# A change to a kernel

A Trainium2 kernel in raw Bass. Each change is traced through the code before it is run; then its result is given, and at the end why.

## The inputs

From the reference program:

~~~python
D_MODEL = 1024
BATCH = 1
SEQ = 256
DEPTH = 2
EPS = 1e-6
ROPE_THETA = 10000.0
D_FF = 2816
GDN_HEADS = 4
GDN_DK = 128
GDN_DV = 128
GDN_CONV = 4
GDN_CHUNK = 64
RET_HEADS = 4
RET_DK = 64
RET_DV = 128
RET_CHUNK = 64
DIL_HEADS = 4
DIL_DH = 128
DIL_PATTERNS = ((128, 1), (512, 4), (2048, 16))
DIFF_HEADS = 4
DIFF_DK = 64
DIFF_DV = 128
Q_BLOCK = 128
GDN_QK_W = GDN_HEADS * GDN_DK
GDN_V_W = GDN_HEADS * GDN_DV
GDN_CONV_W = 2 * GDN_QK_W + GDN_V_W
RET_QK_W = RET_HEADS * RET_DK
RET_V_W = RET_HEADS * RET_DV
IN0_SPLITS = (GDN_CONV_W, GDN_V_W, GDN_HEADS, GDN_HEADS, RET_QK_W, RET_QK_W, RET_V_W, RET_V_W)
IN0_W = sum(IN0_SPLITS)
MIX0_W = GDN_V_W + RET_V_W
DIL_W = DIL_HEADS * DIL_DH
DIFF_QK_W = DIFF_HEADS * 2 * DIFF_DK
DIFF_V_W = DIFF_HEADS * DIFF_DV
IN1_SPLITS = (DIL_W, DIL_W, DIL_W, DIFF_QK_W, DIFF_QK_W, DIFF_V_W)
IN1_W = sum(IN1_SPLITS)
MIX1_W = DIL_W + DIFF_V_W
MEM_LEN = 256
GROUP_WIDTH = D_MODEL // 2
D_MIX = 3 * GROUP_WIDTH
MOBA_HEAD_DIM = 64
def setup_inputs(seed=0):
    out = dict(first_inputs(seed))
    for name, value in second_inputs(seed + 1).items():
        if name != "x":
            out[name + "_2"] = value
    return out
def setup_inputs(seed=0):
    import zlib
    import numpy as np
    out = dict(_drawn_inputs(seed))
    spreads = {}
    factors = {'l0_ffn1_norm': 3.757,
     'l0_gdn_norm': 5.034,
     'l0_ffn2_norm': 6.21,
     'l1_ffn1_norm': 6.699,
     'l1_mix_norm': 3.939,
     'l1_lambda_q1': 5.287,
     'l1_lambda_k1': 7.792,
     'l1_lambda_q2': 4.146,
     'l1_lambda_k2': 7.163,
     'l1_diff_norm': 6.354,
     'l1_ffn2_norm': 8.0,
     'norm_g_2': 4.076,
     'moba_q_norm_2': 8.0,
     'moba_k_norm_2': 8.0,
     'hgrn_lb_logits_2': 3.26,
     'hgrn_o_norm_2': 6.318,
     'mem_norm_g_2': 8.0,
     'mem_q_norm_2': 8.0,
     'mem_k_norm_2': 8.0}
    for name, (base, spread) in spreads.items():
        noise = np.random.default_rng([zlib.crc32(name.encode()), seed]).standard_normal(out[name].shape)
        drawn = base * np.exp(spread * noise) if base else spread * noise
        out[name] = jnp.asarray(drawn.astype(out[name].dtype))
    for name, factor in factors.items():
        out[name] = (out[name] * factor).astype(out[name].dtype)
    return out
~~~

## The kernel

This version passes the check below. Parts that the changes do not touch are left out, as marked.

~~~python
import math
from contextlib import ExitStack
import numpy as np
import concourse.bass as bass
from concourse import mybir
F32 = mybir.dt.float32
F32R = mybir.dt.float32r
I32 = mybir.dt.int32
U32 = mybir.dt.uint32
ALU = mybir.AluOpType
ACT = mybir.ActivationFunctionType
AX = mybir.AxisListType.X
P = 128
SEQ = 256
# ... lines 15 to 46 left out
def tables():
# ... lines 48 to 59 left out
    def rope(dim):
# ... lines 61 to 75 left out
    cos64, sin64 = rope(64)
    cos128, sin128 = rope(128)
# ... lines 78 to 82 left out
    keep = np.ones((P, SEQ), f)
# ... lines 84 to 90 left out
    sets = [
        [("ident", np.eye(P)), ("ones", np.ones((P, P))), ("ones64", part // 64 == free // 64),
         ("eps", np.full((P, 1), EPS)), ("one", np.ones((P, 1)))],
# ... lines 94 to 101 left out
    arrays, places = [], []
    for s in sets:
# ... lines 104 to 108 left out
        places.append(where)
    return arrays, places
# ... lines 111 to 117 left out
def rounds(steps, units):
    return [[(engine, kind, (units[r - lag],)) for engine, kind, lag in steps if 0 <= r - lag < len(units)]
            for r in range(len(units) + max(lag for _, _, lag in steps))]
def lagged(steps, units):
    return sum(rounds(steps, units), [])
def merge(*chains):
    return [sum((c[i] for c in chains if i < len(c)), []) for i in range(max(map(len, chains)))]
def weave(chain, pieces, places):
    out, rest = [], []
    pieces = sorted(zip(places, range(len(pieces)), pieces))
# ... lines 128 to 140 left out
NORM_COLS = [("pe", "cn_sum", 1), ("act", "cn_sq", 0), ("act", "cn_rstd", 1), ("dve", "cn_use", 1)]
# ... lines 142 to 144 left out
ROPE = [("pe", "swap", 0), ("dve", "rope", 0)]
NORM_ROPE = NORM_COLS + [("pe", "swap", 2), ("dve", "rope", 2)]
def next_gain(tag):
    i = GAINS.index(tag) + 1
    if tag == "mix0":
        return []
    return [("pool", "load", ("gain_" + GAINS[i],))] if i < len(GAINS) else []
def norm_steps(tag):
    out = []
    before = RESIDUALS.get(tag) if tag != "pre1" else None
    for t in range(TILES):
        out += [("dve", "residual", (before, t))] if before else []
        out += [("act", "sumsq", (tag, t)), ("act", "rstd", (tag, t))]
    for t in range(TILES):
        for half in range(2):
            out += [(e, k, (tag, t, half)) for e, k in (("dve", "scale"), ("pe", "turn_x"))]
    for t in range(TILES):
        for half in range(2):
            out += [("act", "x_hi", (tag, t, half)), ("dve", "x_lo", (tag, t, half))]
    if before:
        out += [("dve", "split_lo", (LATE[before][0] - 1,))]
    for n in range(*LATE.get(before, (0, 0))):
        out += [("act", "split_hi", (n,)), ("dve", "split_lo", (n,))]
    return out + next_gain(tag)
def panel_steps(name, extra=None, start=0, stop=None):
    return sum(panel_list(name, extra, start, stop), [])
def panel_list(name, extra=None, start=0, stop=None):
    all_ = []
    for k in range(start, N_OF[name] if stop is None else stop):
        out = []
        all_.append(out)
        n = BASE[name] + k
        out.append(("pe", "panel", (name, k)))
        if not name.startswith("out"):
            out.append(("act", "evacuate", (name, k)))
        late = LATE.get(name, (0, 0))
        if n + SLOTS < PANELS and not late[0] <= n + SLOTS < late[1]:
            out += splits(n + SLOTS)[:1 if n + SLOTS == late[0] - 1 else 2]
        out += (extra or {}).get(k, [])
    return all_
def ffn_tail(f):
    return [("pe", "ffn_down", (f, UPS - 2)), ("act", "split_hi", (BASE[f"ffn{f}"] + N_OF["ffn0"] + 1,)), ("pe", "ffn_down", (f, UPS - 1))]
def ffn_steps(f):
    return norm_steps(f"ffn{f}") + [(e, "ffn", (f,)) for e in ("pe", "act", "dve")]
def delta_rounds():
    both = lambda *steps: [(e, k, (*a, t)) for t in range(TILES) for e, k, *a in steps]
    out = [[("act", "softplus", ()), ("dve", "g", ())]]
    out += merge([[("pe", "cumsum", ())], [("dve", "gc", ())] + both(("dve", "gap"), ("act", "decay")), both(("dve", "decay_mask"))],
                 rounds(NORM_COLS, [("dq", 0), ("dq", 1), ("dk", 0), ("dk", 1)]))
    out += [[("dve", "q_decayed", ()), ("pe", "turn_v", (0,)), ("pe", "turn_v", (1,)), ("dve", "v_beta", (0,)), ("dve", "v_beta", (1,)),
             ("pe", "turn_k", ()), ("dve", "k_decayed", ())],
            both(("pe", "kq"), ("dve", "qk_decay")),
            both(("pe", "kk"), ("dve", "a_low")) + [("act", "silu", ("in0", 9)), ("act", "logs", ())], both(("pe", "turn_a"), ("dve", "base16")),
            both(("pe", "pow2"), ("act", "pow2_n"), ("dve", "pow2_a")), both(("pe", "pow4"), ("act", "pow4_n"), ("dve", "pow4_a")),
            both(("pe", "pow8"), ("act", "pow8_a"), ("dve", "pow8_m")), both(("pe", "pow16"), ("dve", "pow16_m")),
            both(("pe", "turn_m"), ("act", "t_rows"), ("pool", "corner", 0))]
    for s in range(3):
        out += [both(("pe", "double_y", s), ("act", "y", s)),
                both(("pe", "double", s), ("dve", "doubled", s), *([("pool", "corner", s + 1)] if s < 2 else []))]
    return out
def delta_end():
    return [[("pe", "u", (0,)), ("act", "v_new", (0,))], [("pe", "state", ()), ("act", "state_copy", ())],
            [("pe", "from_state", ()), ("dve", "v_less", ())], [("pe", "u", (1,)), ("act", "v_new", (1,))],
            [("pe", "delta_out", (0,))]] + merge([[("pe", "delta_out", (1,))]], rounds(NORM_COLS, [("do", 0), ("do", 1)]))
def retention_rounds():
    return (rounds(ROPE, [("r64", 0), ("r64", 1)])
            + rounds([("pe", "ret_out", 1), ("pe", "ret_scores", 0), ("dve", "ret_decay", 0)], [0, 1, 2, 3])
            + rounds(NORM_COLS, [("ro", 0), ("ro", 1)]))
def hgrn_rounds(l):
    out = [[("dve", "f_abs", (l,)), ("act", "f_ln", (l,))], [("dve", "f_log", (l,))]]
    if l:
        out += [[("act", "f_ln2", (l,)), ("dve", "f_log2", (l,))]]
    out += [[("act", "k_gate", (l,)), ("dve", "cum_f", (l,))], [("pe", "diagonal", (l,)), ("dve", "diagonal_in", (l,))]]
    ahead = len(out)
    for r in range(8 + 2):
        out.append([(e, k, (l, v)) for e, k, v in
                    [("dve", "gap_f", r), ("act", "decay_f", r), ("dve", "q_level", r - 1), ("pool", "k_level", r - 1),
                     ("pe", "level", r - 2), ("dve", "level_in", r - 2)] if 0 <= v < 8])
    return out + [[("pe", "hgrn_out", (l, g)) for g in (0, 1)]], ahead
def last_mixer(l):
    hgrn, ahead = hgrn_rounds(l)
# ... lines 226 to 232 stand in the diff
              [[]] * (h + 11) + [[("dve", "gate_out", ((f"moba{l}", g),)) for g in (0, 1)]],
              [[]] * h + rounds(ATTEND, [(f"moba{l}", i) for i in range(8)] + [(f"matt{l}", i) for i in range(4)]),
              [[]] * (h + 13) + [y_splits(l, 0), y_splits(l, 2)]]
    if l == 0:
# ... lines 237 to 243 stand in the diff
    return [("act", "y_hi", (l, b)), ("dve", "y_lo", (l, b))]
def splits(*ns):
    return [(e, k, (n,)) for n in ns for e, k in (("act", "split_hi"), ("dve", "split_lo"))]
def mem_norm(l):
    tag = f"mem{l}"
    return [("pool", "load", (tag,))] + [("act", k, (tag, t)) for t in (0, 1) for k in ("sumsq", "rstd")] + \
        [(e, k, (tag, t, half)) for t in (0, 1) for half in (0, 1) for e, k in (("dve", "scale"), ("pe", "turn_x"))] + next_gain(tag)
def split_rows(tag):
    return [s for t in (0, 1) for half in (0, 1) for s in (("act", "x_hi", (tag, t, half)), ("dve", "x_lo", (tag, t, half)))]
def order():
    out = [("sp", "load", (x,)) for x in ("x", "gain_ffn0", "const", "small")]
    out += [("pool", "zero", ()), ("pool", "load", ("tab1",)), ("act", "logs", ())]
    i = norm_steps("ffn0").index(("act", "x_hi", ("ffn0", 0, 0)))
    out += norm_steps("ffn0")[:i] + splits(0) + norm_steps("ffn0")[i:] + splits(1, 2)
    out += [("act", "wab_hi", ()), ("dve", "wab_lo", ())] + ffn_steps(0)[-3:] + ffn_tail(0)
    out += norm_steps("mix0")
    for p, (product, evacuate, *late) in enumerate(panel_list("in0", None, 0, 6)):
        out += [product, evacuate, ("act", "tap", (p,)), ("dve", "conv", (p,))] + [("act", "conv_silu", (p - 1,))][:p] + late
        if p == 0:
            out += [("pe", "ab_mm", ())]
    out += [("act", "conv_silu", (5,)), ("act", "logs", ()), ("act", "ab_exp", ()), ("dve", "ab", ())]
    out += weave(delta_rounds(), halves(panel_list("in0", None, 6)), [0, 0, 0, 1, 2, 3, 4, 5, 5, 8, 10, 12, 14, 16, 18, 20])
    out += sum(merge(delta_end(), retention_rounds()), [])
    out += [("pool", "load", ("gain_ffn1",)), ("pool", "load", ("tab2",))] + panel_steps("out0")
    out += ffn_steps(1) + ffn_tail(1) + ffn_steps(2) + ffn_tail(2) + norm_steps("mix1") + [("dve", "lam_mul", ())]
    out += panel_steps("in1", {0: [("pe", "lam_sum", ())], 1: [("act", "lam_exp", ()), ("dve", "lam", ())]}, 0, 4)
    out += weave(rounds(ROPE, [("r64b", g) for g in (0, 2, 1, 3)]), panel_list("in1", None, 4, 8), range(4))
    ropes = [[(e, k, (("r128", g),)) for g in pair for e, k, _ in ROPE] for pair in ((0, 2), (1, 3))]
    heads = rounds(ATTEND_TWO, [("dif", h) for h in range(4)] + [("dil", h) for h in range(4)])
    pair = lambda *steps: [(e, k, (("fo", g),)) for e, k in steps for g in (0, 1)]
    norms = [pair(("act", "cn_sq")), pair(("pe", "cn_sum"), ("act", "cn_rstd"), ("dve", "cn_use"))]
    out += weave(merge(ropes, heads, [[]] * 7 + norms, [[]] * 9 + [[("dve", "gate_out", (("dil", 0),))]]),
                 halves(panel_list("in1", None, 8)), [0, 0, 1, 1, 2, 3, 4, 5])
    out += [("dve", "gate_out", (("dil", 1),))]
    out += [("pool", "load", ("tab3",)), ("pool", "load", ("pos",))] + panel_steps("out1")
    out += ffn_steps(3) + mem_norm(0)[:5]
    product, *late, last = ffn_tail(3)
    out += mem_norm(0)[5:] + [product] + late + split_rows("mem0") + [last]
    first, *others = panel_list("mem0")
    for t in range(TILES):
        out += [("dve", "residual", ("ffn3", t)), ("act", "sumsq", ("final", t)), ("act", "rstd", ("final", t))]
    out += [("dve", "scale", ("final", t, half)) for t in (0, 1) for half in (0, 1)] + next_gain("final")
    out += [("dve", "split_lo", (LATE["ffn3"][0] - 1,))] + splits(*range(*LATE["ffn3"])) + first
    out += [("act", k, ("pre0", t)) for t in (0, 1) for k in ("sumsq", "rstd")]
    for l in range(2):
        out += others[0] + others[1]
        out += [("dve", "scale", (f"pre{l}", t, half)) for t in (0, 1) for half in (0, 1)] + next_gain(f"pre{l}")
        out += others[2] + [("pe", "turn_x", (f"pre{l}", t, half)) for t in (0, 1) for half in (0, 1)] + split_rows(f"pre{l}")
        angles = {1: [("dve", "angle", ())], 3: [("act", "sines", ())]} if l == 0 else None
        out += panel_steps(f"in2_{l}", angles, 0, 4) + [("act", "logs", ())] + last_mixer(l)
        if l == 0:
            turns = [("pe", "turn_x", ("mem1", t, half)) for t in (0, 1) for half in (0, 1)]
            out += panel_steps("out2_0", None, 0, 4) + turns + panel_steps("out2_0", None, 4) + split_rows("mem1")
            first, *others = panel_list("mem1")
            out += [("dve", "residual", ("out2_0", t)) for t in range(TILES)]
            out += [("act", k, ("pre1", t)) for t in (0, 1) for k in ("sumsq", "rstd")]
            out += [("dve", "split_lo", (LATE["out2_0"][0] - 1,))] + splits(*range(*LATE["out2_0"])) + first
        else:
            out += panel_steps("out2_1")
    for t in range(TILES):
        out += [("dve", "residual", ("out2_1", t)), ("pool", "store", (t,))]
    return out
ORDER = order()
COUNT_AT = {}
_counts = {}
for _e, _k, _a in ORDER:
    if _k not in UNCOUNTED:
        _counts[_e] = _counts.get(_e, 0) + 1
        assert (_e, _k, _a) not in COUNT_AT, (_e, _k, _a)
        COUNT_AT[_e, _k, _a] = _counts[_e]
def at(engine, kind, *args):
    return COUNT_AT[engine, kind, args]
def build(nc, x_in, mem_in, pos_in, panels, gains, small_in, tab0, tab1, tab2, tab3, out):
    with ExitStack() as ctx:
        def sb(name, shape, dt=F32):
            return ctx.enter_context(nc.sbuf_tensor(name, shape, dt))
        def sem(name):
# ... lines 321 to 339 left out
        ps = ctx.enter_context(nc.psum_tensor("ps", [P, 8, 512], F32))
# ... lines 341 to 350 left out
        def sm(name, j=0, n=1):
            a, _ = SMALL[name]
            return small[:, a + j:a + j + n]
# ... lines 354 to 361 left out
        def grid(ap, a):
            return ap.rearrange("p (a b) -> p a b", a=a)
# ... lines 364 to 369 left out
        qk = region(3120, 8, SEQ)
# ... lines 371 to 386 left out
        state = region(2048, 4, P)
        k_dec = region(2560, 4, P)
        q_dec = gain[:, 0:512].rearrange("p (h n) -> p h n", h=4)
        ret_p = region(12336, 4, 384)
        cqk = region(0, 8, SEQ)
        cv = region(2048, TILES, 512)
        dv = region(3072, TILES, 512)
        dqk = region(7168, 8, SEQ)
        km = region(0, 4, SEQ)
        vm = region(1024, TILES, 512)
        mo_qk = region(2048, 8, SEQ)
        probs = region(4096, 2, 2, 512)
        p_t = region(6144, 2, 512)
        mem_squares = region(7168, TILES * D)
        qh = region(9216, 4, SEQ)
        fh = region(10240, 4, SEQ)
        mo_v = region(9216, TILES, 512)
        qm = region(10240, 4, SEQ)
        ih = region(11264, TILES, 512)
        z2 = region(12288, 12, SEQ)
        assert 15360 <= WORK
        hg = [region(4096 + 1024 * i, 4, SEQ) for i in range(4)]
        k_g, q_l = hg[0], (hg[1], hg[2])
        dec_f = [grid(pair[:, 1024 * i:1024 * i + 1024], 4) for i in range(2)]
        k_l = [grid(xn[:, 1024 * i:1024 * i + 1024], 4) for i in range(2)]
        h_s = region(7168, TILES, 4, P)
        h_s01 = region(8192, 4, P)
        positions = region(4096, SEQ).bitcast(I32)
        cos_a = table[:, TABLE_W - 512:TABLE_W - 256]
        sin_a = table[:, TABLE_W - 256:TABLE_W]
        ang, turns = region(5120, SEQ), region(6144, SEQ)
        sumsq, rstd = stat[:, 0:2], stat[:, 2:4]
        b_exp, beta, xa, e_sp = (stat[:, 4 + 8 * i:12 + 8 * i] for i in range(4))
        g_col, gc, e_gc, bge = (stat[:, 36 + 8 * i:44 + 8 * i] for i in range(4))
        e_alog, e_kd = stat[:, 68:72], stat[:, 72:76]
        nmax = (stat[:, 76:80], stat[:, 80:84])
        dens = (stat[:, 84:88], stat[:, 88:92])
        lam_c = stat[:, 92:96]
        dgain = stat[:, 96:97]
        zero4 = stat[:, 97:98]
        lbd, lbn, lbl = stat[:, 4:12], stat[:, 12:20], stat[:, 20:28]
        done = {e: sem(f"{e}_done") for e in ("pe", "act", "dve", "pool")}
        pe_done, act_done, dve_done, pool_done = (done[e] for e in ("pe", "act", "dve", "pool"))
        act_chain, dve_chain = sem("act_chain"), sem("dve_chain")
        panel_loaded = [sem(f"panel_loaded_{i}") for i in range(SLOTS)]
        panel_hi, panel_lo, panel_used = sem("panel_hi"), sem("panel_lo"), sem("panel_used")
        silu_done, gate_read, gate_hi, gate_ready = (sem(n) for n in ("silu_done", "gate_read", "gate_hi", "gate_ready"))
        loads = [a[0] for e, k, a in ORDER if k == "load"]
        loaded = {n: sem(f"loaded_{n}") for n in loads}
        stored = sem("stored")
        tile_ready = sem("tile_ready")
        def evac(name, k):
            return ("act", "evacuate", name, k)
        ropes = {}
        for g in range(2):
            ropes["r64", g] = (rqk[:, 2 * g:2 * g + 2], tab(1, "swap64"), tab(1, "cos64"), tab(1, "sin64"), 2 + g, evac("in0", 13))
        for g in range(4):
            ropes["r128", g] = (cqk[:, 2 * g:2 * g + 2], tab(2, "swap128"), tab(2, "cos128"), tab(2, "sin128"), 6 + g // 2,
                                evac("in1", 4 + g))
            ropes["r64b", g] = (dqk[:, 2 * g:2 * g + 2], tab(2, "swap64"), tab(2, "cos64"), tab(2, "sin64"), 6 + g // 2,
                                evac("in1", g))
            for l in range(2):
                unit_ = ((f"mq{l}", f"mk{l}")[g // 2], g % 2)
                ropes[unit_] = (mo_qk[:, 2 * g:2 * g + 2], tab(3, "swapp"), cos_a, sin_a, 2 + g // 2, ("dve", "cn_use", unit_))
        rope_list = [a for e, k, a in ORDER if k == "swap"]
        rope_index = {a[0]: i for i, a in enumerate(rope_list)}
        norms = {}
        for g in range(2):
            s2 = slice(2 * g, 2 * g + 2)
            s4 = slice(4 + 2 * g, 6 + 2 * g)
            ones, ones64 = cst("ones"), cst("ones64")
            norms["dq", g] = (qk[:, s2], ones, 1.0, P ** -0.5, qk[:, s2], None, None, g, ("act", "conv_silu", g))
            norms["dk", g] = (qk[:, s4], ones, 1.0, 1.0, qk[:, s4], None, None, g, ("act", "conv_silu", 2 + g))
            norms["do", g] = (grid(ps[:, 6 + g], 2), ones, 1 / P, sm("gdn"), None, z0[:, s2], 2 * g, g, ("pe", "delta_out", g))
            norms["ro", g] = (grid(ps[:, 4 + g], 2), ones, 1 / P, 1.0, None, rg[:, s2], 4 + 2 * g, 2 + g, ("pe", "ret_out", 2 * g + 1))
            norms["fo", g] = (grid(ps[:, 6 + g], 2), ones, 1 / P, dgain, None, None, 4 + 2 * g, g, ("pe", "attend", ("dif", 2 * g + 1)))
            for l in range(2):
                norms[f"mq{l}", g] = (mo_qk[:, s2], ones64, 1 / 64, sm(f"mq{l}"), mo_qk[:, s2], None, None, 0, evac(f"in2_{l}", 6 + g))
# ... lines 465 to 471 stand in the diff
        atts = {}
        for h in range(4):
            o = lambda b, j: ps[:, b, SEQ * j:SEQ * (j + 1)]
            col = slice(P * h, P * h + P)
            atts["dil", h] = ([(cqk[:, h], cqk[:, 4 + h])], cv[:, :, col], o(4 + h // 2, h % 2), False, tab(2, "union"),
                              tab(2, "times"), P ** -0.5, ("dve", "rope", ("r128", 3)))
            atts["dif", h] = ([(dqk[0:64, h], dqk[0:64, 4 + h]), (dqk[64:128, h], dqk[64:128, 4 + h])], dv[:, :, col],
                              o(6 + h // 2, h % 2), False, tab(2, "causal"), None, 0.125,
                              ("dve", "rope", ("r64b", 2 + h // 2)))
            for l in range(2):
                atts[f"matt{l}", h] = ([(qm[:, h], km[:, h])], vm[:, :, col], o(6 + h // 2, h % 2), True, None, None, P ** -0.5,
                                       ("dve", "cn_use", (f"sq{l}", 1)))
        for h in range(8):
            r = slice(64 * (h % 2), 64 * (h % 2) + 64)
            for l in range(2):
                atts[f"moba{l}", h] = ([(mo_qk[r, h // 2], mo_qk[r, 4 + h // 2])], mo_v[:, :, 64 * h:64 * h + 64],
                                       ps[r, 6 + h // 4, SEQ * (h // 2 % 2):SEQ * (h // 2 % 2) + SEQ], False, tab(3, "causal"), None, 0.125,
                                       ("dve", "rope", (f"mk{l}", h // 4)))
        att_list = [a[0] for e, k, a in ORDER if k == "scores"]
        att_index = {u: i for i, u in enumerate(att_list)}
        gates = {}
        for g in range(2):
            gates["dil", g] = (None, 4 + g, ("dil", 2 * g + 1))
            for l in range(2):
                gates[f"moba{l}", g] = (z2[:, 2 * g:2 * g + 2], 6 + g, (f"moba{l}", 4 * g + 3))
                gates[f"matt{l}", g] = (z2[:, 8 + 2 * g:10 + 2 * g], 6 + g, (f"matt{l}", 2 * g + 1))
        def score_bank(unit, m, back=False):
            i = att_index[unit]
            two = lambda u_: len(atts[u_][0]) == 2
            if back:
                return 1 if two(unit) or (i and two(att_list[i - 1])) else 2
            return m if two(unit) else i % 2
        def spans(full):
            return [(0, 256), (256, 512)] if full else [(0, 128), (128, 384)]
        dest = {}
        for k in range(6):
            dest["in0", k] = (raw_qkv[:, 2 * k:2 * k + 2, 4:260], "cols", ACT.Copy)
        rows = lambda r, k: r[:, :, UPW * k:UPW * (k + 1)]
        blocks = lambda r, k: r[:, 2 * k:2 * k + 2]
        for k in range(2):
            dest["in0", 6 + k] = (blocks(z0, k), "cols", ACT.Copy)
            dest["in0", 8 + k] = (blocks(rg, k), "cols", ACT.Copy)
            dest["in0", 10 + k] = (blocks(rqk, k), "cols", ACT.Copy)
            dest["in0", 12 + k] = (rows(rv, k), "rows", ACT.Copy)
            dest["in1", 8 + k] = (rows(dv, k), "rows", ACT.Copy)
            dest["in1", 10 + k] = (rows(cv, k), "rows", ACT.Copy)
            for l in range(2):
                dest[f"in2_{l}", k] = (blocks(qh, k), "cols", ACT.Silu)
                dest[f"in2_{l}", 2 + k] = (blocks(fh, k), "cols", ACT.Copy)
                dest[f"in2_{l}", 4 + k] = (rows(ih, k), "rows", ACT.Copy)
                dest[f"in2_{l}", 16 + k] = (blocks(qm, k), "cols", ACT.Copy)
                dest[f"in2_{l}", 18 + k] = (rows(mo_v, k), "rows", ACT.Copy)
                dest[f"mem{l}", k] = (blocks(km, k), "cols", ACT.Copy)
                dest[f"mem{l}", 2 + k] = (rows(vm, k), "rows", ACT.Copy)
        for k in range(4):
            dest["in1", k] = (blocks(dqk, k), "cols", ACT.Copy)
            dest["in1", 4 + k] = (blocks(cqk, k), "cols", ACT.Copy)
            for l in range(2):
                dest[f"in2_{l}", 6 + k] = (blocks(mo_qk, k), "cols", ACT.Copy)
        for k in range(6):
            for l in range(2):
                dest[f"in2_{l}", 10 + k] = (blocks(z2, k), "cols", ACT.Copy)
        def bank_of(name, k):
            return 4 + (BASE[name] + k) % 2
        def source_of(tag, t):
            if tag == "ffn0":
                return x, ("load", "x")
            if tag.startswith("mem"):
                return xn[:, :].rearrange("p (t d) -> p t d", t=TILES), ("load", tag)
            return x, (("dve", "scale", "final", t, 1) if tag == "pre0" else ("dve", "residual", RESIDUALS[tag], t))
        xn_rows = xn[:, :].rearrange("p (t d) -> p t d", t=TILES)
        last_use = {}
        for i, g in enumerate(GAINS[1:]):
            last_use["gain_" + g] = ("dve", "scale", GAINS[i], 1, 1)
        last_use["tab1"] = ("dve", "x_lo", "ffn0", 1, 1)
        last_use["tab2"] = ("dve", "cn_use", ("ro", 1))
        last_use["tab3"] = last_use["pos"] = ("dve", "gate_out", ("dil", 1))
        last_use["mem0"] = ("dve", "x_lo", "ffn3", 1, 1)
# ... lines 550 to 565 left out
        def conv_out(b):
            return qk[:, b] if b < 8 else vc[:, b - 8]
        block = ctx.enter_context(nc.Block())
        places = {"x": (x[:], x_in), "const": (const[:], tab0), "small": (small[:], small_in),
# ... lines 570 to 573 left out
        for i, g in enumerate(GAINS):
            places["gain_" + g] = (gain[:], gains[i:i + 1].broadcast_to([P, D]))
        @block.sync
        def _(sp):
            steps("sp", {"load": lambda tag: sp.dma_start(*places[tag]).then_inc(loaded[tag], 16)})
# ... lines 579 to 592 left out
        def _(pool):
            def load(tag):
                if tag in last_use:
                    pool.wait_ge(done[last_use[tag][0]], at(*last_use[tag]))
                to, of_ = places[tag]
# ... lines 598 to 619 left out
        def _(pe):
# ... lines 621 to 679 left out
            def panel(name, k, parts=(0, 1)):
                n = BASE[name] + k
                if name.startswith("out"):
                    last = {("out0", 0): ("cn_use", ("do", 1)), ("out0", 2): ("cn_use", ("ro", 1)), ("out1", 0): ("cn_use", ("fo", 1)), ("out1", 2): ("gate_out", ("dil", 1))}
                    for l in range(2):
                        last.update({(f"out2_{l}", 0): ("cn_use", (f"ho{l}", 1)), (f"out2_{l}", 2): ("y_lo", l, 2),
# ... lines 686 to 688 left out
                    if (name, k) == ("out0", 0):
                        pe.wait_ge(act_done, at("act", "cn_rstd", ("ro", 1)))
# ... lines 691 to 734 left out
            def turn_k():
                pe.wait_ge(dve_done, at("dve", "v_beta", 0))
                heads(ps[:, 2], lambda h: qk[:, 4 + h, tok(0)], None, turn=True).then_inc(pe_done, 1)
            def kk(t):
                pe.wait_ge(dve_done, at("dve", "k_decayed"))
                heads(ps[:, delta_bank(t, 0)], lambda h: qk[:, 4 + h, tok(t)], lambda h: qk[:, 4 + h, tok(t)]).then_inc(pe_done, 1)
# ... lines 741 to 751 left out
                heads(ps[:, delta_bank(t, 1)], lambda h: pw_n[:, t, h], lambda h: pw_a[:, t, h])
                heads(ps[:, delta_bank(t, 2)], lambda h: pw_a[:, t, h], lambda h: m_mat[:, t, h]).then_inc(pe_done, 1)
            def pow8(t):
                pe.wait_ge(act_done, at("act", "pow4_n", t))
                pe.wait_ge(dve_done, at("dve", "pow4_a", t))
                heads(ps[:, delta_bank(t, 0)], lambda h: pw_n4[:, t, h], lambda h: pw_a4[:, t, h])
                heads(ps[:, delta_bank(t, 2)], lambda h: pw_a4[:, t, h], lambda h: m_mat[:, t, h]).then_inc(pe_done, 1)
            def pow16(t):
                pe.wait_ge(act_done, at("act", "pow8_a", t))
                pe.wait_ge(dve_done, at("dve", "pow8_m", t))
                heads(ps[:, delta_bank(t, 2)], lambda h: pw_a[:, t, h], lambda h: m_mat[:, t, h]).then_inc(pe_done, 1)
            def turn_m(t):
                pe.wait_ge(dve_done, at("dve", "pow16_m", t))
                heads(ps[:, delta_bank(t, 0)], lambda h: m_mat[:, t, h], None, turn=True).then_inc(pe_done, 1)
            def kq(t):
                pe.wait_ge(dve_done, at("dve", "k_decayed"))
                heads(ps[:, 6 + t], lambda h: qk[:, 4 + h, tok(t)], lambda h: qk[:, h, tok(t)]).then_inc(pe_done, 1)
            def double_y(s, t):
                pe.wait_ge(act_done, at("act", "t_rows", t))
                pe.wait_ge(pool_done, at("pool", "corner", s, t))
                if s == 0:
                    pe.wait_ge(dve_done, at("dve", "pow16_m", t))
                else:
                    pe.wait_ge(dve_done, at("dve", "doubled", s - 1, t))
                heads(ps[:, delta_bank(t, 0)], lambda h: pw_n[:, t, h], lambda h: m_mat[:, t, h]).then_inc(pe_done, 1)
            def double(s, t):
                pe.wait_ge(act_done, at("act", "y", s, t))
                ins = heads(ps[:, delta_bank(t, 1)], lambda h: t_mat[:, t, h], lambda h: pw_a[:, t, h])
                if s < 2:
                    ins = heads(ps[:, delta_bank(t, 2)], lambda h: pw_a[:, t, h], lambda h: t_mat[:, t, h])
                ins.then_inc(pe_done, 1)
            def u(t):
                if t == 0:
                    pe.wait_ge(dve_done, at("dve", "doubled", 2, 1))
                else:
                    pe.wait_ge(dve_done, at("dve", "v_less"))
                heads(ps[:, t], lambda h: m_mat[:, t, h], lambda h: v_beta[:, t, h]).then_inc(pe_done, 1)
            def state_mm():
                pe.wait_ge(act_done, at("act", "v_new", 0))
                heads(ps[:, 0], lambda h: k_dec[:, h], lambda h: v_new[:, 0, h]).then_inc(pe_done, 1)
            def from_state():
                pe.wait_ge(act_done, at("act", "state_copy"))
                heads(ps[:, 1], lambda h: qk[:, 4 + h, tok(1)], lambda h: state[:, h]).then_inc(pe_done, 1)
            def delta_out(g):
                pe.wait_ge(act_done, at("act", "v_new", 1))
                pe.wait_ge(dve_done, at("dve", "q_decayed"))
                for i in range(2):
                    h, o = 2 * g + i, ps[:, 6 + g, SEQ * i:SEQ * i + SEQ]
                    pe.matmul(o[:, 0:P], v_new[:, 0, h], decay_t[:, 0, h], start=True, stop=True)
                    pe.matmul(o[:, P:SEQ], v_new[:, 1, h], decay_t[:, 1, h], start=True, stop=False)
                    ins = pe.matmul(o[:, P:SEQ], state[:, h], q_dec[:, h], start=False, stop=True)
                ins.then_inc(pe_done, 1)
            def ret_scores(h):
                pe.wait_ge(dve_done, at("dve", "rope", ("r64", 1)))
                if h >= 2:
                    pe.wait_ge(dve_done, at("dve", "ret_decay", h - 2))
                r = slice(64 * (h % 2), 64 * (h % 2) + 64)
                q, k = rqk[r, h // 2], rqk[r, 2 + h // 2]
                pe.matmul(ps[:, 2 + h % 2, 0:SEQ], k[:, 0:P], q, start=True, stop=True)
                pe.matmul(ps[:, 2 + h % 2, SEQ:384], k[:, P:SEQ], q[:, P:SEQ], start=True, stop=True).then_inc(pe_done, 1)
            def weighted(o, v0, v1, first, second, full=False):
                pe.matmul(o, v0, first, start=True, stop=False, skip_group_check=True)
                return pe.matmul(o if full else o[:, P:SEQ], v1, second, start=False, stop=True, skip_group_check=True)
            def ret_out(h):
                pe.wait_ge(dve_done, at("dve", "ret_decay", h))
                weighted(ps[:, 4 + h // 2, SEQ * (h % 2):SEQ * (h % 2) + SEQ], rv[:, 0, P * h:P * h + P], rv[:, 1, P * h:P * h + P],
                         ret_p[:, h, 0:SEQ], ret_p[:, h, SEQ:384]).then_inc(pe_done, 1)
            def swap(unit):
                values, matrix, _, _, bank, ready = ropes[unit]
                pe.wait_ge(done[ready[0]], at(*ready))
                if rope_index[unit] >= 2:
                    pe.wait_ge(dve_done, at("dve", "rope", rope_list[rope_index[unit] - 2][0]))
                for t_ in ("tab1", "tab2", "tab3"):
                    if unit[0] in {"tab1": ("r64",), "tab2": ("r128", "r64b"), "tab3": ("mq0", "mk0", "mq1", "mk1")}[t_]:
                        pe.wait_ge(loaded[t_], 16)
                pe.matmul(ps[:, bank], matrix, values, start=True, stop=True).then_inc(pe_done, 1)
            def cn_sum(unit):
                src, ones, _, _, _, _, _, bank, _ = norms[unit]
# ... lines 830 to 835 stand in the diff
                    pe.wait_ge(dve_done, at("dve", "cn_use", ("ho" + unit[0][2], unit[1])))
                pe.matmul(ps[:, bank], ones, sq[norm_index[unit] % 2], start=True, stop=True).then_inc(pe_done, 1)
            def scores(unit):
                maps, _, _, full, _, _, _, ready = atts[unit]
# ... lines 840 to 846 stand in the diff
                for m, (q, k) in enumerate(maps):
                    bank = ps[:, score_bank(unit, m)]
                    pe.matmul(bank[:, 0:SEQ if full else P], q[:, 0:P], k if full else k[:, 0:P], start=True, stop=True)
                    a = SEQ if full else P
                    ins = pe.matmul(bank[:, a:a + SEQ], q[:, P:SEQ], k, start=True, stop=True)
                ins.then_inc(pe_done, 1)
            def turn_p(unit):
                i, full = att_index[unit], atts[unit][3]
                pe.wait_ge(dve_done, at("dve", "divide", unit))
                if i >= 2:
                    pe.wait_ge(act_done, at("act", "p_cols", att_list[i - 2]))
                p, bank = probs[:, i % 2, 0], ps[:, 2 + i % 2]
                second = SEQ if full else P
                pe.transpose(bank[:, 0:P], p[:, 0:P], ident)
                pe.transpose(bank[:, P:SEQ], p[:, second:second + P], ident)
                if full:
                    pe.transpose(bank[:, SEQ:384], p[:, P:SEQ], ident)
                    ins = pe.transpose(bank[:, 384:512], p[:, 384:512], ident)
                else:
                    ins = pe.transpose(bank[:, SEQ:384], p[:, second + P:second + SEQ], ident)
                ins.then_inc(pe_done, 1)
            def attend(unit):
                _, v, o, full, *_ = atts[unit]
                i = att_index[unit]
                pe.wait_ge(act_done, at("act", "p_cols", unit))
                if unit in (("dil", 0), ("dil", 2)):
                    pe.wait_ge(act_done, at("act", "evacuate", "in1", 11))
                if unit[0].startswith("matt") and unit[1] == 0:
                    pe.wait_ge(dve_done, at("dve", "gate_out", ("moba" + unit[0][4:], 1)))
                p = p_t[:, i % 2]
                weighted(o, v[:, 0], v[:, 1], p[:, 0:SEQ], p[:, SEQ:512] if full else p[:, SEQ:384], full).then_inc(pe_done, 1)
            def lam_sum():
                pe.wait_ge(dve_done, at("dve", "lam_mul"))
                pe.matmul(ps[:, 3, 0:2], cst("ones")[0:64, :], lam_c[0:64, 0:2], start=True, stop=True).then_inc(pe_done, 1)
            def diagonal(l):
                pe.wait_ge(act_done, at("act", "k_gate", l))
                for t in range(TILES):
                    ins = heads(ps[:, 6 + t], lambda h: k_g[:, h, tok(t)], lambda h: qh[:, h, tok(t)])
                ins.then_inc(pe_done, 1)
            def level(l, v):
                pe.wait_ge(dve_done, at("dve", "q_level", l, v))
                pe.wait_ge(pool_done, at("pool", "k_level", l, v))
                if v >= 2:
                    pe.wait_ge(dve_done, at("dve", "level_in", l, v - 2))
                k, q = k_l[v % 2], q_l[v % 2]
                if v < 7:
                    for t in range(TILES):
                        ins = heads(ps[:, 2 * (v % 2) + t], lambda h: k[:, h, tok(t)], lambda h: q[:, h, tok(t)])
                else:
                    ins = heads(ps[:, 2], lambda h: k[:, h, tok(0)], lambda h: q[:, h, tok(1)])
                ins.then_inc(pe_done, 1)
            def hgrn_out(l, g):
                pe.wait_ge(dve_done, at("dve", "level_in", l, 7))
                for i in range(2):
                    h, o = 2 * g + i, ps[:, 6 + g, SEQ * i:SEQ * i + SEQ]
                    v0, v1 = ih[:, 0, P * h:P * h + P], ih[:, 1, P * h:P * h + P]
                    pe.matmul(o[:, 0:P], v0, h_s[:, 0, h], start=True, stop=True)
                    pe.matmul(o[:, P:SEQ], v0, h_s01[:, h], start=True, stop=False)
                    ins = pe.matmul(o[:, P:SEQ], v1, h_s[:, 1, h], start=False, stop=True)
                ins.then_inc(pe_done, 1)
            steps("pe", {"ffn": ffn, "ffn_down": ffn_down, "panel": panel, "half": half_panel, "turn_x": turn_x, "ab_mm": ab_mm, "cumsum": cumsum, "turn_v": turn_v,
                         "turn_k": turn_k, "kk": kk, "turn_a": turn_a, "pow2": pow2, "pow4": pow4, "pow8": pow8, "pow16": pow16,
                         "turn_m": turn_m, "kq": kq, "double_y": double_y, "double": double, "u": u, "state": state_mm,
                         "from_state": from_state, "delta_out": delta_out, "ret_scores": ret_scores, "ret_out": ret_out,
                         "swap": swap, "cn_sum": cn_sum, "scores": scores, "turn_p": turn_p, "attend": attend,
                         "lam_sum": lam_sum, "diagonal": diagonal, "level": level, "hgrn_out": hgrn_out})
        @block.scalar
        def _(act):
            chained = [0]
            def step(ins):
                chained[0] += 1
                ins.then_inc(act_chain, 1)
                act.wait_ge(act_chain, chained[0])
            def split_hi(n, j=None, step_=0):
                s = n % SLOTS
                act.wait_ge(panel_loaded[s], of(j, 16 * (n // SLOTS + 1), 16 * step_ // SLOTS))
                if n >= SLOTS:
                    act.wait_ge(panel_used, of(j, n - SLOTS + 1, step_))
# ... lines 925 to 944 left out
            def wab_hi():
                act.wait_ge(loaded["small"], 16)
                nc.scalar.activation(wab_h[:], sm("wab", 0, 64), ACT.Copy).then_inc(act_done, 1)
# ... lines 948 to 974 left out
            def silu(name, k):
                act.wait_ge(act_done, at("act", "evacuate", name, k))
                for z in (z0, rg) if name == "in0" else (z2[:, 0:4], z2[:, 4:8], z2[:, 8:12]):
                    ins = nc.scalar.activation(z, z, ACT.Silu)
                ins.then_inc(act_done, 1)
            def tap(p):
# ... lines 981 to 983 left out
                for i in range(2):
                    b = 2 * p + i
                    ins = nc.scalar.activation(conv_out(b), raw_qkv[:, b, 4:260], ACT.Copy, scale=sm("conv", 4 * b + 3))
# ... lines 987 to 998 left out
            def softplus():
# ... lines 1000 to 1002 left out
                nc.scalar.activation(e_alog, sm("alog", 0, 4), ACT.Exp).then_inc(act_done, 1)
# ... lines 1004 to 1036 left out
            def cn_sq(unit):
                src, *_, ready = norms[unit]
# ... lines 1039 to 1043 left out
            def cn_rstd(unit):
                _, _, inv, _, _, _, _, bank, _ = norms[unit]
# ... lines 1046 to 1070 left out
            def y_hi(l, b):
                act.wait_ge(dve_done, at("dve", "gate_out", (f"moba{l}" if b < 4 else f"matt{l}", b // 2 % 4)))
                act.wait_ge(panel_used, BASE[f"in2_{l}"] + N_OF[f"in2_{l}"])
                nc.scalar.activation(act_hi[:, out_block(b)], z2[:, b:b + 2], ACT.Copy).then_inc(act_done, 1)
# ... lines 1075 to 1099 left out
            steps("act", {"split_hi": split_hi, "ffn": ffn, "wab_hi": wab_hi, "sumsq": sumsq_, "rstd": rstd_, "x_hi": x_hi,
                          "evacuate": evacuate, "silu": silu, "logs": logs_and_exps, "tap": tap, "conv_silu": conv_silu, "ab_exp": ab_exp, "softplus": softplus,
                          "decay": decay, "pow2_n": pow2_n, "pow4_n": pow4_n, "pow8_a": pow8_a, "t_rows": t_rows, "y": y,
                          "v_new": v_new_, "state_copy": state_copy, "cn_sq": cn_sq, "cn_rstd": cn_rstd, "exp": exp_,
# ... lines 1104 to 1106 left out
        def _(dve):
# ... lines 1108 to 1148 left out
            def wab_lo():
                dve.wait_ge(act_done, at("act", "wab_hi"))
                finish(tt(wab_l[:], sm("wab", 0, 64), wab_h[:].bitcast(F32), ALU.subtract))
# ... lines 1152 to 1171 left out
            def conv(p):
                dve.wait_ge(act_done, at("act", "tap", p))
                for k in (2, 1, 0):
                    for i in range(2):
                        b = 2 * p + i
                        ins = stt(conv_out(b), raw_qkv[:, b, 1 + k:1 + k + SEQ], sm("conv", 4 * b + k), conv_out(b), ALU.mult, ALU.add)
                    (step if k else finish)(ins)
            def ab():
# ... lines 1180 to 1182 left out
                step(tt(grid(xa, 2), grid(ps[:, 6, 0:16], 2)[:, :, 4:8], spread(sm("dt", 0, 4), 2), ALU.add))
# ... lines 1184 to 1205 left out
            def q_decayed():
                finish(tt(q_dec, q_dec, qk[:, 0:4, P:SEQ], ALU.mult))
# ... lines 1208 to 1254 left out
            def rope(unit):
# ... lines 1256 to 1266 left out
            def cn_use(unit):
                src, _, _, k, to, gate, b, _, _ = norms[unit]
                dve.wait_ge(act_done, at("act", "cn_rstd", unit))
# ... lines 1270 to 1286 left out
            def y_lo(l, b):
                dve.wait_ge(act_done, at("act", "y_hi", l, b))
                finish(tt(act_lo[:, out_block(b)], z2[:, b:b + 2], act_hi[:, out_block(b)].bitcast(F32), ALU.subtract))
# ... lines 1290 to 1324 left out
            def lam_mul():
                v = sm("lam", 0, 4)[0:64, :]
                step(tt(lam_c[0:64, 0:2], v[:, 0:2], v[:, 2:4], ALU.mult))
                finish(ts(dgain, sm("diff"), 1.0 - LAMBDA_INIT, None, ALU.mult))
# ... lines 1329 to 1348 left out
            def f_abs(l):
# ... lines 1350 to 1352 left out
                if l:
                    a, b = sm("lb", 0, 4), sm("lb", 4, 4)
# ... lines 1355 to 1411 left out
            steps("dve", {"split_lo": split_lo, "ffn": ffn, "wab_lo": wab_lo, "residual": residual, "scale": scale, "x_lo": x_lo,
# ... lines 1413 to 1415 left out
                          "doubled": doubled, "v_less": v_less, "ret_decay": ret_decay, "rope": rope, "cn_use": cn_use,
# ... lines 1417 to 1419 left out
def kernel(**inputs):
# ... lines 1421 to 1459 left out
    for l in range(2):
        put(f"mq{l}", np.tile(a["moba_q_norm_2"][l], 2)[:, None])
        put(f"mk{l}", np.tile(a["moba_k_norm_2"][l], 2)[:, None])
        put(f"sq{l}", a["mem_q_norm_2"][l][:, None])
        put(f"sk{l}", a["mem_k_norm_2"][l][:, None])
        put(f"ho{l}", a["hgrn_o_norm_2"][l][:, None])
# ... lines 1466 to 1477 left out
~~~

## The check

Each version is built for the chip and then run in the instruction-level simulator with its race detector on. The run must end, and the outputs must be finite and agree with the reference within bounds. A version can fail by a data race, a semaphore race, a deadlock, NaN or inf, wrong values, a read of memory that it has not written, or a refusal by the build. The simulator fills memory that was never written with NaN and refuses most reads of bytes that still belong to an earlier tile.

## Change 1, to the kernel above

~~~diff
--- before.py
+++ after.py
@@ -226,7 +226,7 @@
     hgrn[ahead + 9] += [("act", "silu", (f"in2_{l}", 15)), ("act", "logs", ())]
     n = ahead + 9
     qk = [(f"mq{l}", 0), (f"mk{l}", 0), (f"mq{l}", 1), (f"mk{l}", 1)]
-    h = n + 7
+    h = n + 5
     chains = [rounds(NORM_COLS, [(f"sk{l}", 0), (f"sk{l}", 1)]), hgrn,
               [[]] * n + rounds(NORM_COLS, qk + [(f"ho{l}", 0), (f"ho{l}", 1), (f"sq{l}", 0), (f"sq{l}", 1)]),
               [[]] * (n + 2) + rounds(ROPE, qk),
@@ -237,7 +237,7 @@
         load, *stats = mem_norm(1)
         chains += [[[]] * (h + 1) + [[load]] + [[]] * 3 + [[s for s in stats if s[1] in ("sumsq", "rstd")]] +
                    [[s for s in stats if s[1] == "scale"] + next_gain("mem1")]]
-    places = [min(i // 2, n - 2) for i in range(24)] + [n, n + 1, n + 2, n + 3] + [n + 4, n + 5, n + 7, n + 8]
+    places = [min(i // 2, n - 2) for i in range(24)] + [n + i for i in range(8)]
     out = weave(merge(*chains), halves(panel_list(f"in2_{l}", None, 4)), places)
     return out + [("dve", "gate_out", ((f"matt{l}", g),)) for g in (0, 1)] + y_splits(l, 8) + y_splits(l, 10)
 def y_splits(l, b):
@@ -465,7 +465,7 @@
                 norms[f"mk{l}", g] = (mo_qk[:, s4], ones64, 1 / 64, sm(f"mk{l}"), mo_qk[:, s4], None, None, 1, evac(f"in2_{l}", 8 + g))
                 norms[f"sq{l}", g] = (qm[:, s2], ones, 1 / P, sm(f"sq{l}"), qm[:, s2], None, None, 6 + g, evac(f"in2_{l}", 16 + g))
                 norms[f"sk{l}", g] = (km[:, s2], ones, 1 / P, sm(f"sk{l}"), km[:, s2], None, None, 6 + g, evac(f"mem{l}", g))
-                norms[f"ho{l}", g] = (grid(ps[:, 6 + g], 2), ones, 1 / P, sm(f"ho{l}"), None, z2[:, 4 + 2 * g:6 + 2 * g], 8 + 2 * g, g,
+                norms[f"ho{l}", g] = (grid(ps[:, 6 + g], 2), ones, 1 / P, sm(f"ho{l}"), None, z2[:, 4 + 2 * g:6 + 2 * g], 8 + 2 * g, 2 + g,
                                       ("pe", "hgrn_out", l, g))
         norm_list = [a[0] for e, k, a in ORDER if k == "cn_sum"]
         norm_index = {u: i for i, u in enumerate(norm_list)}
@@ -830,6 +830,8 @@
                 pe.wait_ge(act_done, at("act", "cn_sq", unit))
                 if unit[0] in ("mq0", "mq1") and unit[1] == 0:
                     pe.wait_ge(dve_done, at("dve", "level_in", int(unit[0][2]), 7))
+                if unit[0][:2] == "ho":
+                    pe.wait_ge(dve_done, at("dve", "rope", ("mk" + unit[0][2], 1)))
                 if unit[0] == "fo":
                     pe.wait_ge(dve_done, at("dve", "mask_max", ("dil", 3)))
                 if unit[0][:2] == "sq":
@@ -840,7 +842,7 @@
                 pe.wait_ge(done[ready[0]], at(*ready))
                 i = att_index[unit]
                 if unit[0].startswith("moba") and unit[1] < 2:
-                    pe.wait_ge(act_done, at("act", "cn_rstd", ("ho" + unit[0][4], 1)))
+                    pe.wait_ge(act_done, at("act", "cn_rstd", ("mk" + unit[0][4], 1)))
                 back = score_bank(unit, 0, True)
                 if i >= back:
                     pe.wait_ge(dve_done, at("dve", "mask_max", att_list[i - back]))
~~~

### Trace

1. Hunks in order.
- `h = n + 5`: the attention chain, the moba `gate_out`, `y_splits` and the mem1 chain start two rounds earlier. The norm chain (n) and rope chain (n+2) stay.
- `places`: the last eight pieces (halves of in2 panels 16 to 19: `qm`, `qm`, `mo_v`, `mo_v`) go to n..n+7; the last three move from n+5, n+7, n+8 to n+5, n+6, n+7.
- `norms["ho"]`: sum bank g becomes 2+g.
- `cn_sum`: for ho, a new wait on `dve rope (mk, 1)`.
- `scores`: moba 0 and 1 wait on `cn_rstd (mk,1)` instead of `cn_rstd (ho,1)`.

2. Rounds. Norm units i=0..7 are mq0, mk0, mq1, mk1, ho0, ho1, sq0, sq1. `cn_sq` runs at n+i; `cn_sum`, `cn_rstd`, `cn_use` at n+i+1. So ho0 sums at n+5, ho1 at n+6, sq0 at n+7, sq1 at n+8. Ropes run at n+2 (mq0), n+3 (mk0), n+4 (mq1), n+5 (mk1). Scores of moba0 come at n+5 at the earliest; ATTEND's lags are left out. `merge` orders a round as norm, rope, attention.

3. Can the new ho wait be met? Round n+5 on PE: `cn_sum(ho,0)` comes from the norm chain, then `swap(mk,1)` from the rope chain. On DVE: `cn_use(ho,0)`, then `rope(mk,1)`. PE now runs `pe.wait_ge(dve_done, at("dve", "rope", ("mk"+l, 1)))` inside `cn_sum(ho,0)`, ahead of `swap(mk,1)` in its own stream.

4. Check of the round count. `rounds(steps, units)` gives unit `r - lag` in round r. With `cn_sum` lag 1, ho0 (index 4) appears at r=5, prefixed by `[[]] * n`: round n+5. ROPE has lag 0; mk1 is `qk[3]`, r=3, prefixed by n+2: round n+5. Both land in one round. `merge` is `sum((c[i] for c in chains ...))` in chain order, and the norm chain is listed third, the rope chain fourth. Round n+5 therefore holds: pe `cn_sum(ho0)`, act `cn_sq(ho1)`, act `cn_rstd(ho0)`, dve `cn_use(ho0)`, pe `swap(mk1)`, dve `rope(mk1)`. The same alignment fits the passing code: `swap(mk1)` needs `cn_use(mk,1)`, issued at n+4.

5. Does `weave` reorder a round? Its body is left out; its arguments are rounds, pieces and places, so it inserts panel halves, and the argument below rests on the listed order within round n+5.

6. The cycle, using printed lines only.
- PE in `cn_sum(ho,0)` waits for `dve_done >= at(rope, (mk,1))`.
- `dve_done` is a running count in ORDER sequence; `cn_use(ho,0)` precedes `rope(mk,1)` on DVE, so DVE must pass `cn_use(ho,0)` first.
- `cn_use` begins `dve.wait_ge(act_done, at("act", "cn_rstd", unit))`.
- `cn_rstd(ho,0)` reads the sum bank written by the `cn_sum(ho,0)` matmul; its wait lines are left out, but the passing code needs it behind that matmul.
- A second path closes too: `rope(mk,1)` consumes the product of `swap(mk,1)`, which sits behind the blocked `cn_sum` on PE.
The Trainium skill, "Trainium Architecture — The Big Picture", states that each engine has its own instruction stream and that engines meet only through semaphores. PE stops at the wait, the matmul never issues, and DVE never reaches the count. This happens first at l=0, round n+5, on every schedule.

7. Is anything met earlier? Rounds before n+5 change only by placement: pieces at n..n+4 are as before (n, n+1, n+2, n+3, n+4), and the sixth stays at n+5. The mem1 load sits at h+1 = n+6, after the stall. Bank 2+g is first written by the blocked matmul, so no new PSUM access executes. Up to the stall the streams match the passing version.

8. Build. `at("dve","rope",("mk0",1))`: ORDER holds `("dve","rope",(unit,))` with unit `("mk0",1)`, and `unit[0][2]` of "ho0" is "0"; the key exists. `at("act","cn_rstd",("mk0",1))` exists as well. The matmul into `ps[:, 2]` writes one bank of 512 fp32, same shape as before. No space changes.

9. Remaining places, not reached. Banks 2 and 3 also serve `turn_p` (`ps[:, 2 + i % 2]`), whose waits are `divide` and `p_cols` only; with attention starting at n+5 an overlap with `cn_rstd(ho,1)` on bank 3 is possible. `attend` for moba writes banks 6 and 7, which hold the ho source and the sq sums through n+8, and `mo_v` shares `region(9216)` with `qh`; these are possible races further on. Act `cn_rstd(mk,1)` at n+4 does release banks 0 and 1 for scores.

10. Weighing. The wait cycle of step 6 is certain on every schedule and lies at the first changed instruction; the bank 2/3 and 6/7 overlaps are only possible and lie behind it. The forecast is a deadlock in `cn_sum(("ho0", 0))`.

Verdict before the run: it deadlocks (chance of passing: 3 in 100).

### Result

The version deadlocked.

~~~text
DeadlockException: Deadlock detected!
simulate(): machine quiescent with 13 timeline(s) still parked — deadlock:
  Core 0: DVE waits for ACT, ACT waits for PE, PE waits for DVE.
  The program has branches, so an instruction said to be still to come may never run.
  Core 0: DVE is stuck at I-11635 (TensorScalarPtr, kernel.py:1276): act_done (Sem101) is 214 and must be >= 215. ACT I-9620 (Activation, kernel.py:1053) would add 1, but comes 2 instructions after I-9617, where ACT is stuck; 135 more instructions would add to it.
  Core 0: ACT is stuck at I-9617 (EventSemaphore, just before kernel.py:1052): pe_done (Sem100) is 144 and must be >= 145. PE I-6337 (Matmult, kernel.py:839) would add 1, but PE is stuck at it; 109 more instructions would add to it.
  Core 0: PE is stuck at I-6337 (Matmult, kernel.py:839): dve_done (Sem102) is 201 and must be >= 203. DVE I-11641 (TensorTensor, kernel.py:1268) would add 1, but comes 3 instructions after I-11635, where DVE is stuck; 131 more instructions would add to it.
  Core 0: PL is s
~~~

## Trying a fix

Trace step 6 found it: PE at I-6337 needs `dve_done` 203, `rope(mk,1)`; DVE, at 201, is held in `cn_use(ho,0)` for `act_done` 215; ACT needs `pe_done` 145 from I-6337. Each ho sum must wait only for its own bank's last rope: mq for bank 2, mk for 3.

~~~diff
--- before.py
+++ after.py
@@ -832,5 +832,5 @@
                     pe.wait_ge(dve_done, at("dve", "level_in", int(unit[0][2]), 7))
                 if unit[0][:2] == "ho":
-                    pe.wait_ge(dve_done, at("dve", "rope", ("mk" + unit[0][2], 1)))
+                    pe.wait_ge(dve_done, at("dve", "rope", (("mq", "mk")[unit[1]] + unit[0][2], 1)))
                 if unit[0] == "fo":
                     pe.wait_ge(dve_done, at("dve", "mask_max", ("dil", 3)))
~~~

`rope(mq,1)` runs in round n+4, before `cn_use(ho,0)` on DVE; `swap(mk,1)` precedes `cn_sum(ho,1)` on PE, so both waits can be met. Each still covers the last rope read of its bank. The remaining risk is the earlier attention in banks 2, 3, 6 and 7, which likely follows the ho and sq reads through the ACT order behind `divide` and `p_cols`; the `ATTEND` lags are left out. A pass is likely. Chance of passing: 88 in 100.

The patched version passed the check.

The pass confirms that both ho waits can be met, and the detector reported no race in the earlier attention; nothing was run on a chip. The patch cures the wait cycle, keeps the change whole and orders no more than each bank needs. "must wait only" is too strong: placing `rounds(ROPE, qk)` ahead of the norm chain in `last_mixer` would also put `swap(mk,1)` and `rope(mk,1)` before the steps that blocked them. The argument on banks 2, 3, 6 and 7 guessed at left-out `ATTEND` lags.

## Why change 1 failed

The rule comes from the code: the `done` semaphores are running counts in `ORDER`, so a wait can only name a step that its engine reaches without the waiter.

The starting kernel had the same chain order but no such wait, since ho summed into banks 0 and 1.

A chip would hang too (not run): the Trainium skill, "Debugging Trainium Hangs", names unsatisfiable semaphore waits as a cause.

The trace in hindsight. The forecast was right. Steps 3, 4 and 6 decided it. Step 1 is false in "the last three move": the sixth piece stays at n+5, and two move, n+7 to n+6 and n+8 to n+7, as step 7 partly corrects. Step 7 is false in "Bank 2+g is first written by the blocked matmul": `level` and the `swap` of mq and mk (bank `2 + g // 2`) write banks 2 and 3 earlier; the blocked matmul is only the first new write. Step 5 rested on the left-out `weave`, step 6 on the left-out bodies of `cn_rstd` and `rope`; the message confirms ACT's wait on `pe_done`. Step 9's overlaps on banks 2/3 and 6/7 rested on ATTEND's left-out lags; the patched version keeps the earlier attention, and the race detector reported nothing there.

To carry over. When a wait on another engine's running count is added to a merged schedule, compute the round and chain position of both steps. Check that the awaited step, the steps ahead of it on its own engine and all that these wait for can finish without the waiter or any step behind the waiter on its engine.
